# A change to a kernel

A Trainium2 kernel in raw Bass. Each change is traced through the code before it is run; then its result is given, and at the end why.

## The inputs

From the reference program:

~~~python
D_MODEL = 1024
BATCH = 1
SEQ = 1024
DEPTH = 1
DEC_BATCH = 1
DEC_SEQ = 256
PAST_LEN = 128
N_META = 16
HEAD_DIM = 64
N_HEADS = 8
N_KV_HEADS = 2
Q_PER_KV = N_HEADS // N_KV_HEADS
ATTN_W = N_HEADS * HEAD_DIM
KV_W = N_KV_HEADS * HEAD_DIM
REC_W = D_MODEL // 2
REC_BLOCKS = 8
REC_BW = REC_W // REC_BLOCKS
MIX_W = ATTN_W + REC_W
IN_COLS = ATTN_W + 2 * KV_W + 2 * REC_W
CONV_W = 4
CONV_LEFT = 2
RG_C = 8.0
WINDOW = 128
ATTN_BLK = 128
ROT_DIM = HEAD_DIM // 4
ROPE_THETA = 500000.0
N_GROUPS = 4
EXP_PER_GROUP = 8
N_EXPERTS = N_GROUPS * EXP_PER_GROUP
TOP_K = 2
D_EXPERT = D_MODEL // 2
MOE_BLK = 256
EPS = 1e-6
kernel_name = 'hymba_rglru_swa_hier_moe_encoder'
~~~

The reference program's inputs, by name, type and shape:

~~~text
x_prompt: float32 [1, 1024, 1024]
x_sample: float32 [1, 256, 1024]
meta_tokens: float32 [16, 1024]
ln_mix_g: float32 [1, 1024]
w_in: float32 [1, 1024, 1792]
conv_w: float32 [1, 4, 512]
conv_b: float32 [1, 512]
w_rgate_fwd: float32 [1, 8, 64, 64]
b_rgate_fwd: float32 [1, 512]
w_igate_fwd: float32 [1, 8, 64, 64]
b_igate_fwd: float32 [1, 512]
lam_fwd: float32 [1, 512]
w_rgate_bwd: float32 [1, 8, 64, 64]
b_rgate_bwd: float32 [1, 512]
w_igate_bwd: float32 [1, 8, 64, 64]
b_igate_bwd: float32 [1, 512]
lam_bwd: float32 [1, 512]
attn_sink: float32 [1, 8]
g_attn_out: float32 [1, 512]
g_rec_out: float32 [1, 512]
w_out: float32 [1, 1024, 1024]
ln_ffn_g: float32 [1, 1024]
w_router_grp: float32 [1, 1024, 4]
b_router_grp: float32 [1, 4]
w_router_exp: float32 [1, 1024, 32]
b_router_exp: float32 [1, 32]
w_exp_gate: float32 [1, 32, 1024, 512]
w_exp_up: float32 [1, 32, 1024, 512]
w_exp_down: float32 [1, 32, 512, 1024]
ln_final_g: float32 [1024]
~~~

## The kernel

This version passes the check below. Parts that the changes do not touch are left out, as marked.

~~~python
from contextlib import ExitStack, contextmanager
import numpy as np
import concourse.bass as bass
from concourse import mybir
F32 = mybir.dt.float32
F32R = mybir.dt.float32r
I32 = mybir.dt.int32
U32 = mybir.dt.uint32
ALU = mybir.AluOpType
ACT = mybir.ActivationFunctionType
AX = mybir.AxisListType
P = 128
D = 1024
META = 16
SEQS = (1024, 256)
REAL = sum(SEQS)
NB = REAL // P
COLS = META + REAL
KD = D // P
HEADS = 8
# ... lines 21 to 23 left out
FT = REC // P
# ... lines 25 to 27 left out
BANK = 512
EXP = 32
# ... lines 30 to 32 left out
RING = 2
# ... lines 34 to 44 left out
ROWS = REAL + P
ROUT = 40
def done(t):
# ... lines 48 to 54 left out
        def sem(name):
            made.append(ctx.enter_context(nc.semaphore(name)))
            return made[-1]
# ... lines 58 to 63 left out
def encoder(nc, a, out):
    top = ExitStack()
    with top:
        def sem(name):
            return top.enter_context(nc.semaphore(name))
        def dram(name, shape, dt):
            return nc.dram_tensor(name, shape, dt, kind="Internal").ap()
        h2_dram = dram("h2_dram", [ROWS, D], F32)
        u_dram = dram("u_dram", [ROWS, D], F32)
        k_dram = dram("k_dram", [P, 2, 2, META + P + REAL + P], F32R)
        list_dram = dram("list_dram", [(EXP + 1) * LIST, 2], I32)
        table_dram = dram("table_dram", [MAXBLK, FIELDS], I32)
        def keep(name, shape, dt=F32):
            return top.enter_context(nc.sbuf_tensor(name, shape, dt))
        gate1 = keep("gate1", [P, NB])
        gate2 = keep("gate2", [P, NB])
        counts = keep("counts", [P, EXP])
        iota_e = keep("iota_e", [P, EXP])
        ident = keep("ident", [P, P])
        eps_t = keep("eps_t", [P, 1])
        with ExitStack() as mixer:
            def mk(name, shape, dt=F32):
                return mixer.enter_context(nc.sbuf_tensor(name, shape, dt))
            feat = mk("feat", [P, 2 * FT, COLS])
            k_pre = mk("k_pre", [P, COLS])
            v_pre = mk("v_pre", [P, COLS])
            with semaphores(nc) as own:
                project(nc, own, a, feat, k_pre, v_pre, ident, eps_t, iota_e, list_dram, h2_dram, u_dram)
            yg, q_pre = feat[:, 0:FT, :], feat[:, FT:2 * FT, :]
            rstd_rec = mk("rstd_rec", [P, NB])
            v_tok = mk("v_tok", [P, (NB + 2) * P])
            v_meta = mk("v_meta", [P, ATTN])
            wo_hi = mk("wo_hi", [P, KD, D], F32R)
            wo_lo = mk("wo_lo", [P, KD, D], F32R)
            keys(nc, sem, a, k_pre, v_pre, yg, k_dram, v_tok, v_meta, wo_hi, wo_lo, rstd_rec, ident, eps_t)
            rec = yg[:, :, META:COLS]
            mix(nc, sem, a, (k_pre, v_pre), q_pre, rec, rstd_rec, wo_hi, wo_lo, k_dram, v_tok, v_meta, ident, eps_t, iota_e,
                gate1, gate2, counts, h2_dram, u_dram, list_dram)
        table = top.enter_context(nc.sbuf_tensor("table", [1, MAXBLK * FIELDS], I32))
        plan(nc, sem, counts, table, table_dram)
        experts(nc, sem, a, ident, eps_t, table, list_dram, u_dram, h2_dram, out)
def project(nc, sem, a, feat, k_pre, v_pre, ident, eps_t, iota_e, list_dram, h2_dram, u_dram):
    with ExitStack() as ctx:
        def sb(name, shape, dt=F32):
            return ctx.enter_context(nc.sbuf_tensor(name, shape, dt))
        XT = FT
        xr = sb("xr", [P, FT, XRW])
        h_hi = sb("h_hi", [P, KD, COLS], F32R)
        h_lo = sb("h_lo", [P, KD, COLS], F32R)
# ... lines 113 to 120 left out
        xn = [r_g[:, 0:D], i_g[:, 0:D]]
        x_in = [t_g[:, 0:D], h_g[:, 0:D]]
        zeros = a_g[:, 0:D]
        spare_rows = 2 * (EXP + 1) * LIST // P
# ... lines 125 to 131 left out
        ssq = [sb(f"ssq{s}", [P, 1]) for s in range(RING)]
        rms = [sb(f"rms{s}", [P, 1]) for s in range(RING)]
        rstd = [sb(f"rstd{s}", [P, 1]) for s in range(RING)]
# ... lines 135 to 147 left out
        fill_dma = sem("fill_dma")
        eps_set = sem("eps_set")
        squared = sem("squared")
# ... lines 151 to 175 left out
        summed = sem("summed")
# ... lines 177 to 179 left out
        def rows(t):
# ... lines 181 to 190 left out
        def _(sp):
            sp.dma_start(ident[:, :], a["ident"]).then_inc(consts_in, 16)
            sp.dma_start(g_bc, a["ln_mix_g"][0].partition_broadcast(P)).then_inc(consts_in, 16)
            def load_x(t, s):
                sp.wait_ge(xn_done, free(t))
                src = a["meta"] if isinstance(t, int) and t == 0 else a["x"][bass.ds(t * P - P, P), :]
                sp.dma_start(x_in[s][0:rows(t), :], src).then_inc(x_arrived[s], 16)
# ... lines 198 to 203 left out
            sp.dma_start(list_dram.rearrange("(p c) o -> p (c o)", p=P), spare).then_inc(fill_dma, 16)
            sp.dma_start(h2_dram[REAL:ROWS, :], zeros).then_inc(fill_dma, 16)
            sp.dma_start(u_dram[REAL:ROWS, :], zeros).then_inc(fill_dma, 16)
            with sp.Fori(0, 4) as i:
                load_x(2 * i + 2, 0)
                load_x(2 * i + 3, 1)
            load_x(NB, 0)
            def load_w(f, s):
                sp.wait_ge(w_lo_done, free(f))
                sp.dma_start(w_raw[s][:, :, :], a["w_in"][bass.ds(f, 1), :, :, :].rearrange("o p k c -> p (o k) c")
                             ).then_inc(w_arrived[s], 16)
            with sp.Fori(0, XT // 2) as i:
                load_w(2 * i + 2, 0)
                load_w(2 * i + 3, 1)
            with sp.Fori(0, FT) as k:
                sp.wait_ge(gates_done, 4 * k + 1)
                sp.dma_start(gates[:, :, :], a["gates"][bass.ds(k, 1), :, :, :].rearrange("o p g c -> p (o g) c")
# ... lines 221 to 224 left out
        def _(pool):
            pool.memset(zeros, 0.0).then_inc(fills, 1)
            pool.iota(iota_e[:, :], pattern=[[1, EXP]], base=0, channel_multiplier=0,
# ... lines 228 to 232 left out
        def _(act):
# ... lines 234 to 239 left out
            def norm(t, s, round_):
                n = rows(t)
                act.wait_ge(x_arrived[s], 16 * (round_ + 1))
                act.wait_ge(x_turned, free(t))
                act.activation(xn[s][0:n, :], x_in[s][0:n, :], ACT.Square, accum_out=ssq[s][0:n, :]).then_inc(squared, 1)
                act.wait_ge(squared, t + 1)
                act.activation(rms[s][0:n, :], ssq[s][0:n, :], ACT.Sqrt, bias=eps_t[0:n, :], scale=1.0 / D).then_inc(rms_done, 1)
            def hi(t, s):
                n = rows(t)
                act.wait_ge(x_turned, done(t))
                act.activation(h_hi[:, :, bass.ds(col(t), n)],
                               tr[s].rearrange("p b (k c) -> p (b k) c", c=P)[:, :, 0:n], ACT.Copy).then_inc(h_hi_done, 1)
            def split_w(f, s, round_):
# ... lines 253 to 257 left out
                act.activation(w_hi[s][:, :, :], w_raw[s][:, :, :], ACT.Copy).then_inc(w_hi_done, 1)
# ... lines 259 to 287 left out
            norm(NB, 0, NB // 2)
# ... lines 289 to 300 left out
            for f in range(2, XT):
                for c in range(NCH):
                    evacuate(f, f % 2, c, put_xr(f))
                if f == 2:
                    split_w(XT, 0, XT // 2)
            act.wait_ge(lam_step, LAM_STEPS)
            act.wait_ge(fill_dma, 48)
            with act.Fori(0, FT) as k:
                for d in range(2):
                    n, f = 2 * k + d, 2 * k + XT + d
                    put = put_flat(lambda c: one(feat, 2 * k + d, c * CH, (c + 1) * CH))
                    if d == 0:
                        split_w(f + 1, 1, k + XT // 2)
# ... lines 314 to 324 left out
                    if d == 0:
                        act.wait_ge(summed, k + 1)
                    act.activation(t_g[:, :], r_g[:, :], ACT.Tanh, scale=one(decay, k, d, d + 1)).then_inc(ta_done, 1)
                    act.activation(a_g[:, :], r_g[:, :], ACT.Exp, scale=one(ndecay, k, d, d + 1)).then_inc(ta_done, 1)
                    act.wait_ge(ta_done, 3 * n + 2)
                    act.activation(r_g[:, :], a_g[:, :], ACT.Square).then_inc(ta_done, 1)
# ... lines 331 to 333 left out
                    if d == 1:
                        act.wait_ge(proj_out, NCH * (XT + k + 1) + 2)
                        act.activation(one(feat, k, 0, COLS), one(feat, k, 0, COLS), ACT.Gelu_apprx_tanh).then_inc(gelu_done, 1)
# ... lines 337 to 342 left out
        def _(dve):
            dve.memset(eps_t[:, :], EPS).then_inc(eps_set, 1)
# ... lines 345 to 349 left out
            dve.sem_inc(summed, 1)
            dve.sem_inc(conv_done, 1)
            dve.sem_inc(rec_done, 2)
            def norm(t, s):
                n = rows(t)
                dve.wait_ge(rms_done, t + 1)
                dve.reciprocal(rstd[s][0:n, :], rms[s][0:n, :]).then_inc(rstd_done, 1)
                dve.wait_ge(rstd_done, t + 1)
                dve.scalar_tensor_tensor(out=xn[s][0:n, :], in0=x_in[s][0:n, :], scalar=rstd[s][0:n, :],
                                         in1=g_bc[0:n, :], op0=ALU.mult, op1=ALU.mult).then_inc(xn_done, 1)
            def lo(t, s):
                n = rows(t)
                dve.wait_ge(h_hi_done, done(t))
                dst = bass.ds(col(t), n)
                dve.tensor_tensor(h_lo[:, :, dst], tr[s].rearrange("p b (k c) -> p (b k) c", c=P)[:, :, 0:n],
                                  h_hi[:, :, dst].bitcast(F32), ALU.subtract).then_inc(h_lo_done, 1)
            def split_w(f, s):
                dve.wait_ge(w_hi_done, done(f))
                dve.tensor_tensor(w_lo[s][:, :, :], w_raw[s][:, :, :], w_hi[s][:, :, :].bitcast(F32),
                                  ALU.subtract).then_inc(w_lo_done, 1)
# ... lines 370 to 372 left out
            dve.tensor_single_scalar(spare, spare, REAL, ALU.add).then_inc(fills, 1)
# ... lines 374 to 410 left out
            def convolve(ft):
# ... lines 412 to 414 left out
                dve.tensor_scalar(conv, src[0], vec(ft, 0), vec(ft, 4), ALU.mult, ALU.add).then_inc(conv_step, 1)
                for j in range(1, 4):
                    dve.wait_ge(conv_step, 3 * ft + j)
                    dve.scalar_tensor_tensor(out=conv if j < 3 else one(xr, ft, 0, RW), in0=src[j], scalar=vec(ft, j),
                                             in1=conv, op0=ALU.mult, op1=ALU.add).then_inc(conv_step if j < 3 else conv_done, 1)
# ... lines 420 to 424 left out
            with dve.Fori(0, FT) as k:
                for d in range(2):
# ... lines 427 to 429 left out
                    dve.tensor_tensor(i_g[:, :], i_g[:, :], one(xr, k, 0, RW), ALU.mult).then_inc(ix_done, 1)
                    dve.wait_ge(ta_done, 3 * n + 3)
                    dve.scalar_tensor_tensor(out=t_g[:, :], in0=r_g[:, :], scalar=1.0, in1=t_g[:, :],
                                             op0=ALU.add, op1=ALU.mult).then_inc(v_done, 1)
# ... lines 434 to 437 left out
                    dve.tensor_tensor(i_g[:, :], i_g[:, :], r_g[:, :], ALU.mult).then_inc(u_done, 1)
                    dve.wait_ge(u_done, n + 2)
                    dve.wait_ge(a_cut, n + 1)
                    if d == 0:
                        dve.wait_ge(rec_done, 2 * k + 2)
                        dve.tensor_tensor_scan(h_g[:, :], a_g[:, :], i_g[:, :], 0.0, ALU.mult, ALU.add).then_inc(scanned, 1)
                    else:
                        dve.tensor_tensor_scan(t_g[:, ::-1], a_g[:, ::-1], i_g[:, ::-1], 0.0, ALU.mult,
                                               ALU.add).then_inc(scanned, 1)
                dve.wait_ge(scanned, 2 * k + 3)
                dve.tensor_tensor(h_g[:, :], h_g[:, :], t_g[:, :], ALU.add).then_inc(summed, 1)
                dve.wait_ge(summed, k + 2)
                dve.wait_ge(gelu_done, k + 1)
                for lo_, hi_, at in ((META, T0, META), (OFF1 + META, RW, T0)):
                    dst = one(feat, k, at, at + hi_ - lo_)
                    dve.tensor_tensor(dst, dst, h_g[:, lo_:hi_], ALU.mult).then_inc(rec_done, 1)
            split_w(FTILES - 1, 1)
        @block.tensor
        def _(pe):
# ... lines 457 to 460 left out
            def turn(t, s):
                n = rows(t)
                pe.wait_ge(xn_done, done(t))
# ... lines 464 to 476 left out
            def tile(f, s):
                pe.wait_ge(w_lo_done, done(f))
# ... lines 479 to 494 left out
            for c in range(NCH):
                for f in range(2):
                    for ks in (range(0, KD // 2), range(KD // 2, KD)):
# ... lines 498 to 500 left out
                        pe.wait_ge(h_lo_done, done(LAST_ROWS[c]))
                        pe.wait_ge(w_lo_done, done(f))
# ... lines 503 to 512 left out
def keys(nc, sem, a, k_pre, v_pre, yg, k_dram, v_tok, v_meta, wo_hi, wo_lo, rstd_rec, ident, eps_t):
    with ExitStack() as ctx:
        def sb(name, shape, dt=F32):
            return ctx.enter_context(nc.sbuf_tensor(name, shape, dt))
# ... lines 517 to 525 left out
        square = sb("square", [P, FT, REAL])
# ... lines 527 to 558 left out
        def _(sp):
# ... lines 560 to 572 left out
            for part, (k, done) in enumerate(((k_hi, k_hi_done), (k_lo, k_lo_done))):
                sp.wait_ge(done, 1)
                for g in range(2):
                    for rows in (slice(0, HD), slice(HD, P)):
                        sp.dma_start(k_dram[rows, g, part, :].bitcast(F32), k[g * HD:(g + 1) * HD, :].bitcast(F32)).then_inc(k_stored, 16)
# ... lines 578 to 580 left out
        def _(pool):
# ... lines 582 to 589 left out
            pool.tensor_tensor(k_cos[:, :], k_pre[:, :], cos[:, :], ALU.mult).then_inc(k_cos_done, 1)
# ... lines 591 to 651 left out
def mix(nc, sem, a, spare, q_pre, rec, rstd_rec, w_hi, w_lo, k_dram, v_tok, v_meta, ident, eps_t, iota_e,
        gate1, gate2, counts, h2_dram, u_dram, list_dram):
    with ExitStack() as ctx:
        def sb(name, shape, dt=F32):
            return ctx.enter_context(nc.sbuf_tensor(name, shape, dt))
# ... lines 657 to 661 left out
        before = sb("before_sb", [P, P])
# ... lines 663 to 725 left out
        ps_y = [ctx.enter_context(nc.psum_tensor(f"ps_y{s}", [P, BANK], F32)) for s in range(2)]
        ps_x = ctx.enter_context(nc.psum_tensor("ps_x", [P, BANK], F32))
        waited = sem("m_waited")
# ... lines 729 to 791 left out
        def run(eng, step, peeled=2):
# ... lines 793 to 919 left out
        def _(pe):
# ... lines 921 to 946 left out
            def times_v(t):
                pe.wait_ge(meta_out, t + 1)
                pe.matmul(ps_o[:, :], meta_t[:, :], v_meta[:, :], start=True, stop=False, skip_group_check=True)
                for h in range(HEADS):
                    pe.wait_ge(pt_out, HEADS * t + h + 3)
                    for j in range(3):
                        last = h == HEADS - 1 and j == 2
# ... lines 954 to 1030 left out
        def _(act):
            def exponentials(t, heads):
# ... lines 1033 to 1035 left out
                for h in heads:
                    act.activation(probs[:, h, :], probs[:, h, :], ACT.Exp, bias=nmax[:, h:h + 1],
                                   accum_out=rowsum[:, h:h + 1]).then_inc(exp_done, 1)
            def sink_and_rec(t):
# ... lines 1040 to 1044 left out
                act.activation(r_hi[:, :, :], rec[:, :, bass.ds(t * P, P)], ACT.Copy).then_inc(r_hi_done, 1)
            def probs_out(t, heads):
                for h in heads:
# ... lines 1048 to 1050 left out
                    act.activation(probs_t[:, h, :], ps_t[h % 2][:, 0:WIN], ACT.Copy).then_inc(pt_out, 1)
            def meta_copy(t):
                act.wait_ge(meta_turned, t + 1)
                act.activation(meta_t[:, :], ps_o[:, 0:P], ACT.Copy).then_inc(meta_out, 1)
# ... lines 1055 to 1059 left out
            def route(b):
                act.wait_ge(route_step, ROUTE_STEPS * b + AT_NGTOP)
                act.activation(gexp[:, :], logits[:, 0:4], ACT.Exp, bias=ngtop[:, :], accum_out=gsum[:, :]).then_inc(gexp_done, 1)
# ... lines 1063 to 1070 left out
            def attn_rms(b):
# ... lines 1072 to 1075 left out
                act.activation(junk[:, :], attn_o[:, :], ACT.Square, accum_out=ssq_a[:, :]).then_inc(ssq_a_done, 1)
                act.wait_ge(ssq_a_done, b + 1)
                act.wait_ge(rstd_a_done, b) if not isinstance(b, int) or b > 0 else None
                act.activation(rms_a[:, :], ssq_a[:, :], ACT.Sqrt, bias=eps_t[:, :], scale=1.0 / ATTN).then_inc(rms_a_done, 1)
            def attn_split(b):
                act.wait_ge(y_done, 4 * b) if not isinstance(b, int) or b > 0 else None
                act.wait_ge(ao_turned, b + 1)
                act.activation(a_hi[:, :, :], ps_t[0][:, :].rearrange("p (k c) -> p k c", c=P), ACT.Copy).then_inc(a_hi_done, 1)
            def h2_rms(b, s):
# ... lines 1085 to 1089 left out
                act.activation(u[:, :], xh[s][:, :], ACT.Square, accum_out=ssq_h[:, :]).then_inc(ssq_h_done, 1)
                act.wait_ge(ssq_h_done, b + 1)
                act.wait_ge(rstd_h_done, b) if not isinstance(b, int) or b > 0 else None
                act.activation(rms_h[:, :], ssq_h[:, :], ACT.Sqrt, bias=eps_t[:, :], scale=1.0 / D).then_inc(rms_h_done, 1)
# ... lines 1094 to 1120 left out
        def _(dve):
# ... lines 1122 to 1128 left out
            def rope_q(t, s):
                dve.wait_ge(q_swapped, 16 * len(ROTATED) * (t + 1))
                dve.wait_ge(tables_in[s], tables_of(t, s))
                dve.tensor_tensor(q_sin[:, :].rearrange("p (h c) -> p h c", c=P), q_alt[:, :].rearrange("p (h c) -> p h c", c=P),
                                  sin[s][:, :].unsqueeze(1).to_broadcast([P, 4, P]), ALU.mult).then_inc(q_sin_done, 1)
                dve.wait_ge(q_sin_done, t + 1)
                dve.wait_ge(q_cos_done, t + 1)
                dve.tensor_tensor(q_cos[:, :], q_cos[:, :], q_sin[:, :], ALU.add).then_inc(q_summed, 1)
# ... lines 1137 to 1142 left out
            def softmax_max(t, s, heads):
                for h in heads:
# ... lines 1145 to 1152 left out
                    dve.tensor_tensor_reduce(probs[:, h, :], ps_sc[h % 2][:, 0:KEYS], mask[s][:, :], HD ** -0.5, sink[:, h:h + 1],
                                             ALU.add, ALU.max, smax[:, h:h + 1]).then_inc(scaled, 1)
                h = heads[-1]
                dve.wait_ge(scaled, HEADS * t + h + 3)
                dve.tensor_scalar(nmax[:, h - 3:h + 1], smax[:, h - 3:h + 1], -1.0, None, ALU.mult).then_inc(nmax_done, 1)
            def sink_diff(t):
                dve.wait_ge(nmax_done, 2 * t + 2)
                dve.wait_ge(sink_e_done, t) if not isinstance(t, int) or t > 0 else None
                dve.tensor_tensor(sink_d[:, :], sink[:, :], nmax[:, :], ALU.add).then_inc(sink_d_done, 1)
# ... lines 1162 to 1200 left out
            def attn_split(b):
                dve.wait_ge(a_hi_done, b + 1)
                dve.wait_ge(y_done, 4 * b) if not isinstance(b, int) or b > 0 else None
                dve.tensor_tensor(a_lo[:, :, :], ps_t[0][:, :].rearrange("p (k c) -> p k c", c=P), a_hi[:, :, :].bitcast(F32),
                                  ALU.subtract).then_inc(a_lo_done, 1)
# ... lines 1206 to 1209 left out
            def residual(b, s, part, i):
# ... lines 1211 to 1217 left out
                dve.scalar_tensor_tensor(out=xh[s][:, half(i)], in0=ps_y[i][:, :], scalar=factor, in1=xh[s][:, half(i)],
                                         op0=ALU.mult, op1=ALU.add).then_inc(y_read, 1)
            def ffn_norm(b, s):
# ... lines 1221 to 1224 left out
                dve.scalar_tensor_tensor(out=u[:, :], in0=xh[s][:, :], scalar=rstd_h[:, 0:1], in1=g_ffn[:, :],
                                         op0=ALU.mult, op1=ALU.mult).then_inc(u_done, 1)
# ... lines 1227 to 1246 left out
            def attn_output(t):
# ... lines 1248 to 1250 left out
                dve.tensor_tensor(den[:, :], rowsum[:, :], sink_e[:, :], ALU.add).then_inc(den_done, 1)
# ... lines 1252 to 1259 left out
                dve.tensor_tensor(attn_o[:, :].rearrange("p (h c) -> p h c", c=HD), ps_o[:, :].rearrange("p (h c) -> p h c", c=HD),
                                  rden[:, :].unsqueeze(2).to_broadcast([P, HEADS, HD]), ALU.mult).then_inc(ao_done, 1)
            def step(t, b1, b2, s):
# ... lines 1263 to 1275 left out
                if b2 is not None:
                    route(b2)
                if b1 is not None:
                    residual(b1, 1 - s, 1, 0)
                    residual(b1, 1 - s, 1, 1)
                if b2 is not None:
                    place(b2, s)
                if t is not None and has_next(t):
                    rope_q(t + 1, 1 - s)
                if b1 is not None:
                    ffn_norm(b1, 1 - s)
                if t is not None and has_next(t):
                    split_q(t + 1)
            rope_q(0, 0)
            split_q(0)
            dve.wait_ge(sink_in, 16)
# ... lines 1292 to 1297 stand in the diff
            return ctx.enter_context(nc.sbuf_tensor(name, shape, dt))
        ones = sb("p_ones", [P, EXP])
        blocks_i = sb("blocks_i", [P, EXP], I32)
        blocks = sb("blocks", [P, EXP])
        block_end = sb("block_end", [P, EXP])
        n_col = sb("n_col", [P, 1])
        before_n = sb("before_n", [P, EXP])
        weighed = sb("weighed", [P, EXP])
# ... lines 1306 to 1310 left out
        row_i = sb("row_i", [P, FIELDS], I32)
# ... lines 1312 to 1322 left out
        def _(dve):
# ... lines 1324 to 1338 left out
            then(dve.tensor_tensor(offset[:, :], n_col[:, :], n_blocks[:, :], ALU.subtract))
            then(dve.tensor_scalar(row[:, 0:1], n_experts[:, :], float(EXP - 1), None, ALU.min))
            then(dve.tensor_scalar(real[:, :], n_experts[:, :], float(EXP), None, ALU.is_lt))
            then(dve.scalar_tensor_tensor(out=row[:, 2:3], in0=offset[:, :], scalar=0.0, in1=real[:, :],
                                          op0=ALU.is_equal, op1=ALU.mult))
            then(dve.tensor_scalar(offset[:, :], offset[:, :], float(P), None, ALU.mult))
            then(dve.tensor_tensor(offset[:, :], offset[:, :], real[:, :], ALU.mult))
            then(dve.scalar_tensor_tensor(out=row[:, 1:2], in0=n_experts[:, :], scalar=float(LIST), in1=offset[:, :],
                                          op0=ALU.mult, op1=ALU.add))
            then(dve.tensor_scalar(row[:, 3:4], block_end[:, EXP - 1:EXP], -2.0, None, ALU.add))
# ... lines 1349 to 1351 left out
        def _(sp):
            sp.wait_ge(step, PLAN_STEPS)
            sp.dma_start(table_dram, row_i[0:MAXBLK, :]).then_inc(table_out, 16)
            sp.wait_ge(table_out, 16)
            sp.dma_start(table[:, :], table_dram.rearrange("(o n) c -> o (n c)", o=1)).then_inc(table_in, 16)
            sp.wait_ge(table_in, 16)
def experts(nc, sem, a, ident, eps_t, table, list_dram, u_dram, h2_dram, out):
    with ExitStack() as ctx:
        def sb(name, shape, dt=F32):
            return ctx.enter_context(nc.sbuf_tensor(name, shape, dt))
        KG, KDN = 4, 2
        CHUNK = KG * FE
        def chunks(name, dt=F32):
            return [sb(f"{name}{c}", [P, CHUNK], dt) for c in range(2)]
        raw_g, raw_u, raw_d = chunks("raw_g"), chunks("raw_u"), chunks("raw_d")
        g_hi, u_hi, d_hi = chunks("g_hi", F32R), chunks("u_hi", F32R), chunks("d_hi", F32R)
# ... lines 1368 to 1373 stand in the diff
        silu = sb("silu", [P, FE])
        hid = sb("hid", [P, FE])
        h_hi = sb("hid_hi", [P, FT, P], F32R)
# ... lines 1377 to 1387 stand in the diff
        ps_x = ctx.enter_context(nc.psum_tensor("ps_ex", [P, 2, BANK], F32))
        ps_h = ctx.enter_context(nc.psum_tensor("ps_eh", [P, FE], F32))
        waited = sem("e_waited")
        waited_sp = sem("e_waited_sp")
        g_arrived = [sem(f"e_g_arrived{c}") for c in range(2)]
        u_arrived = [sem(f"e_u_arrived{c}") for c in range(2)]
        d_arrived = [sem(f"e_d_arrived{c}") for c in range(2)]
        g_hi_done, u_hi_done, d_hi_done = sem("e_g_hi_done"), sem("e_u_hi_done"), sem("e_d_hi_done")
        g_lo_done, u_lo_done, d_lo_done = sem("e_g_lo_done"), sem("e_u_lo_done"), sem("e_d_lo_done")
        g_used, u_used, d_used = sem("e_g_used"), sem("e_u_used"), sem("e_d_used")
        ix_x_in = sem("e_ix_x_in")
        ix_y_in = sem("e_ix_y_in")
        ix0_in = sem("e_ix0_in")
        y_listed = sem("e_y_listed")
# ... lines 1402 to 1410 left out
        y_out = sem("e_y_out")
        y_added = sem("e_y_added")
        g_in = sem("c_g_in")
        z_in = [sem(f"c_z_in{b}") for b in range(NB)]
        squared = sem("c_squared")
        rms_done = sem("c_rms_done")
# ... lines 1417 to 1422 stand in the diff
        block = ctx.enter_context(nc.Block())
        def field(eng, n, c, top):
            at = FIELDS * n + c
            where = slice(at, at + 1) if isinstance(n, int) else bass.ds(at, 1)
            return eng.value_load(table[0:1, where], min_val=0, max_val=top)
        def is_new(eng, m):
            return field(eng, m, 2, 1)
        def blocks_less_2(eng):
            return eng.value_load(table[0:1, 3:4], min_val=EXP - 2, max_val=MOSTBLK - 2)
        @block.sync
        def _(sp):
            def load(weights, k, e, c, kind):
                raw, arrived = kind[0], kind[3]
                src = weights[bass.ds(e, 1), :, :].rearrange("o (c p k) f -> c p (o k f)", p=P, k=k)[c]
                sp.dma_start(raw[c][:, :], src).then_inc(arrived[c], 16)
            def load_new(m, weights, k, kind):
                e, new = field(sp, m, 0, EXP - 1), is_new(sp, m)
                lo_done, arrived = kind[5], kind[3]
                for c in range(2):
                    sp.wait_ge(lo_done, 2 * m - 1 + c)
                    sp.sem_inc(waited_sp, 1)
                    with sp.If(new > 0):
                        load(weights, k, e, c, kind)
                    with sp.If(new < 1):
                        sp.sem_inc(arrived[c], 16)
            at = field(sp, 0, 1, EXP * LIST)
            sp.dma_start(ix_x[:, :], list_dram[bass.ds(at, P), :]).then_inc(ix0_in, 16)
            sp.dma_start(ix_y[:, :], list_dram[bass.ds(at, P), :]).then_inc(ix0_in, 16)
            for weights, k, kind in ((a["w_gate"], KG, gates), (a["w_up"], KG, ups), (a["w_down"], KDN, downs)):
# ... lines 1452 to 1454 left out
            sp.dma_start(g_final[:, :], a["ln_final_g"][0].partition_broadcast(P)).then_inc(g_in, 16)
            load_new(1, a["w_gate"], KG, gates)
            load_new(1, a["w_up"], KG, ups)
            load_new(2, a["w_gate"], KG, gates)
# ... lines 1459 to 1469 stand in the diff
            for b in range(NB):
                sp.wait_ge(normed, b + 1)
                sp.dma_start(out[b * P:(b + 1) * P, :], z[b]).then_inc(stored, 16)
            sp.wait_ge(stored, 16 * NB)
        @block.gpsimd
        def _(pool):
            def list_of(m, dst, done):
                at = field(pool, m, 1, EXP * LIST)
                pool.dma_start(dst[:, :], list_dram[bass.ds(at, P), :]).then_inc(done, 16)
            def list_x(m):
                pool.wait_ge(x_in, 16 * m)
                pool.sem_inc(waited, 1)
                list_of(m, ix_x, ix_x_in)
            def list_y(m):
                pool.wait_ge(y_added, 16 * m)
                pool.sem_inc(waited, 1)
                list_of(m, ix_y, ix_y_in)
                pool.wait_ge(ix_y_in, 16 * m)
                pool.sem_inc(y_listed, 1)
            def gather(m):
                if isinstance(m, int) and m == 0:
                    pool.wait_ge(ix0_in, 32)
                else:
                    pool.wait_ge(ix_x_in, 16 * m)
                    pool.wait_ge(x_turned, m)
# ... lines 1495 to 1504 stand in the diff
            for m in range(1, 3):
                list_x(m)
# ... lines 1507 to 1522 stand in the diff
            pe.sem_inc(y_out, 1)
            pe.sem_inc(h_lo_done, 1)
            def turn_x(m):
# ... lines 1526 to 1528 left out
                for c in range(2):
                    for k in range(KG):
                        mm = pe.transpose(ps_x[:, c, k * P:(k + 1) * P], x[:, c * FE + k:(c + 1) * FE:KG], ident[:, :])
                mm.then_inc(x_turned, 1)
            def product(ps, n, kind):
                hi, lo, lo_done, used = kind[1], kind[2], kind[5], kind[6]
                for c in range(2):
                    pe.wait_ge(lo_done, 2 * n + c + 1)
                    for k in range(KG):
                        for j, (xs, w) in enumerate(((x_hi, hi), (x_hi, lo), (x_lo, hi))):
# ... lines 1539 to 1541 left out
            def gate(n):
                pe.wait_ge(x_lo_done, n + 1)
                if not isinstance(n, int) or n > 0:
                    pe.wait_ge(silu_done, n)
                product(ps_g, n, gates)
            def up(n):
                if not isinstance(n, int) or n > 0:
                    pe.wait_ge(hid_done, n)
                product(ps_u, n, ups)
            def turn_hid(m):
                pe.wait_ge(hid_done, m + 1)
                pe.wait_ge(h_lo_done, m + 1)
                for c in range(2):
                    for k in range(KDN):
# ... lines 1556 to 1570 stand in the diff
            turn_x(0)
            gate(0)
# ... lines 1573 to 1586 stand in the diff
                raw, hi, arrived, hi_done, used = kind[0], kind[1], kind[3], kind[4], kind[6]
                for c in range(2):
                    act.wait_ge(arrived[c], 16 * m + 16)
                    if not isinstance(m, int) or m > 0:
                        act.wait_ge(used, 2 * m - 1 + c)
                    act.activation(hi[c][:, :], raw[c][:, :], ACT.Copy).then_inc(hi_done, 1)
# ... lines 1593 to 1602 left out
            def x_split(m):
                act.wait_ge(x_turned, m + 1)
                act.activation(x_hi[:, :, :], ps_x[:, :, :].rearrange("p b (k c) -> p (b k) c", c=P), ACT.Copy).then_inc(x_hi_done, 1)
            def silu_of(n):
                act.wait_ge(g_used, 2 * n + 2)
                if not isinstance(n, int) or n > 0:
                    act.wait_ge(hid_done, n)
                act.activation(silu[:, :], ps_g[:, :], ACT.Silu).then_inc(silu_done, 1)
# ... lines 1611 to 1621 stand in the diff
            silu_of(0)
            split_new(1, gates)
            x_split(1)
# ... lines 1625 to 1646 stand in the diff
                raw, hi, lo, hi_done, lo_done = kind[0], kind[1], kind[2], kind[4], kind[5]
                for c in range(2):
                    dve.wait_ge(hi_done, 2 * m + c + 1)
                    dve.tensor_tensor(lo[c][:, :], raw[c][:, :], hi[c][:, :].bitcast(F32), ALU.subtract).then_inc(lo_done, 1)
# ... lines 1651 to 1660 left out
            def x_split(m):
                dve.wait_ge(x_hi_done, m + 1)
                dve.tensor_tensor(x_lo[:, :, :], ps_x[:, :, :].rearrange("p b (k c) -> p (b k) c", c=P),
                                  x_hi[:, :, :].bitcast(F32), ALU.subtract).then_inc(x_lo_done, 1)
            def hidden(n):
                dve.wait_ge(u_used, 2 * n + 2)
                dve.wait_ge(silu_done, n + 1)
                if not isinstance(n, int) or n > 0:
                    dve.wait_ge(hid_turned, n)
                dve.tensor_tensor(hid[:, :], ps_u[:, :], silu[:, :], ALU.mult).then_inc(hid_done, 1)
            def hid_split(m):
                dve.wait_ge(h_hi_done, m + 1)
                dve.tensor_tensor(h_lo[:, :, :], ps_h[:, :].rearrange("p (k c) -> p k c", c=P), h_hi[:, :, :].bitcast(F32),
                                  ALU.subtract).then_inc(h_lo_done, 1)
            split(0, gates)
            x_split(0)
            split(0, ups)
            split_new(1, gates)
            hidden(0)
            x_split(1)
# ... lines 1681 to 1701 stand in the diff
        w = w.reshape(KD, P, -1)
        q = [np.r_[h * HD:(h + 1) * HD, (h + 4) * HD:(h + 5) * HD] for h in range(4)]
        k, v, *rec = (np.arange(c, c + P) for c in range(ATTN, w.shape[2], P))
# ... lines 1705 to 1708 left out
    gates = np.zeros((FT, P, 4, P), f)
    for g, name in enumerate(("w_rgate_fwd", "w_igate_fwd", "w_rgate_bwd", "w_igate_bwd")):
# ... lines 1711 to 1715 left out
    router = np.zeros((D, ROUT), f)
# ... lines 1717 to 1734 left out
    last = (SEQS[0] // P - 1, NB - 1)
# ... lines 1736 to 1739 left out
    before = (np.arange(P)[:, None] < np.arange(P)[None, :]).astype(f)
# ... lines 1741 to 1775 left out
~~~

## The check

Each version is built for the chip and then run in the instruction-level simulator with its race detector on. The run must end, and the outputs must be finite and agree with the reference within bounds. A version can fail by a data race, a semaphore race, a deadlock, NaN or inf, wrong values, a read of memory that it has not written, or a refusal by the build. The simulator fills memory that was never written with NaN and refuses most reads of bytes that still belong to an earlier tile. The race detector takes semaphore waits and drains, with what follows from them, as order. Queue order serves between TensorE's matmuls and transposes, except in the row-tile case below; on another engine it does not order a compute instruction's write after an earlier compute instruction's read, whatever the distance. It also counts as data races, when nothing orders them, two engines on one PSUM bank and 32-partition quadrant, reads included; two matmuls from different row tiles of one tiling mode into one bank and quadrant; and two Pool instructions in which different Q7 cores both read or both write the same 16 partitions, the cores being counted from each operand's start partition. A wait on an engine's compute instruction covers its earlier compute instructions. Most reads of SBUF or PSUM bytes last written under another tensor's name are refused, padding included.

## Change 1, to the kernel above

~~~diff
--- before.py
+++ after.py
@@ -1292,6 +1292,7 @@
             dve.wait_ge(cleared, 4)
             run(dve, step)
 PLAN_STEPS = 18
+EARLY = 4
 def plan(nc, sem, counts, table, table_dram):
     with ExitStack() as ctx:
         def sb(name, shape, dt=F32):
@@ -1368,6 +1369,8 @@
         g_lo, u_lo, d_lo = chunks("g_lo", F32R), chunks("u_lo", F32R), chunks("d_lo", F32R)
         ix_x = sb("ix_x", [P, 2], I32)
         ix_y = sb("ix_y", [P, 2], I32)
+        ix_a = sb("ix_a", [P, 2], I32)
+        ix_b = sb("ix_b", [P, 2], I32)
         x = sb("ex", [P, D])
         x_hi = sb("ex_hi", [P, KD, P], F32R)
         x_lo = sb("ex_lo", [P, KD, P], F32R)
@@ -1377,11 +1380,14 @@
         h_lo = sb("hid_lo", [P, FT, P], F32R)
         y = sb("y_sb", [P, D])
         g_final = sb("g_final", [P, D])
-        ssq = sb("c_ssq", [P, NB])
-        rms = sb("c_rms", [P, NB])
-        rstd = sb("c_rstd", [P, NB])
-        z = [t[:, i * D:(i + 1) * D] for t in (*raw_g, *raw_u, *raw_d) for i in range(2)][0:NB]
-        square = x
+        ssq = sb("c_ssq", [P, NB + 2])
+        rms = sb("c_rms", [P, NB + 2])
+        rstd = sb("c_rstd", [P, NB + 2])
+        z = [t[:, i * D:(i + 1) * D] for t in (*raw_g, *raw_u) for i in range(2)]
+        z += [sb(f"cz{b}", [P, D])[:, :] for b in range(len(z), NB)]
+        z_a = sb("z_a", [P, D])[:, :]
+        z_b = sb("z_b", [P, D])[:, :]
+        square = sb("c_square", [P, D])
         ps_g = ctx.enter_context(nc.psum_tensor("ps_g", [P, FE], F32))
         ps_u = ctx.enter_context(nc.psum_tensor("ps_u", [P, FE], F32))
         ps_y = ctx.enter_context(nc.psum_tensor("ps_ey", [P, 2, BANK], F32))
@@ -1417,6 +1423,14 @@
         rstd_done = sem("c_rstd_done")
         normed = sem("c_normed")
         stored = sem("c_stored")
+        tail_listed = sem("e_tail_listed")
+        a_in = sem("c_a_in")
+        b_in = sem("c_b_in")
+        b_summed = sem("c_b_summed")
+        a_stored = sem("c_a_stored")
+        b_stored = sem("c_b_stored")
+        l_hi_done = sem("e_l_hi_done")
+        l_lo_done = sem("e_l_lo_done")
         gates = (raw_g, g_hi, g_lo, g_arrived, g_hi_done, g_lo_done, g_used)
         ups = (raw_u, u_hi, u_lo, u_arrived, u_hi_done, u_lo_done, u_used)
         downs = (raw_d, d_hi, d_lo, d_arrived, d_hi_done, d_lo_done, d_used)
@@ -1459,11 +1473,18 @@
             load_new(2, a["w_up"], KG, ups)
             load_new(1, a["w_down"], KDN, downs)
             most = blocks_less_2(sp)
-            with sp.Fori(0, most) as i:
+            with sp.Fori(0, most - 1) as i:
                 load_new(i + 3, a["w_gate"], KG, gates)
                 load_new(i + 3, a["w_up"], KG, ups)
                 load_new(i + 2, a["w_down"], KDN, downs)
-            sp.wait_ge(y_added, 16 * most + 32)
+            last = field(sp, most + 1, 0, EXP - 1)
+            for c in range(2):
+                sp.wait_ge(d_lo_done, 2 * most + 1 + c)
+                sp.sem_inc(waited_sp, 1)
+                load(a["w_down"], KDN, last, c, downs)
+            sp.wait_ge(g_lo_done, 2 * most + 4)
+            sp.wait_ge(u_lo_done, 2 * most + 4)
+            sp.wait_ge(y_added, 16 * most)
             sp.sem_inc(waited_sp, 1)
             for b in range(NB):
                 sp.dma_start(z[b], h2_dram[b * P:(b + 1) * P, :]).then_inc(z_in[b], 16)
@@ -1495,10 +1516,10 @@
                 pool.sem_inc(waited, 1)
                 pool.indirect_dma_start(x[:, :], None, u_dram, bass.IndirectOffsetOnAxis(ap=ix_x[:, 0:1], axis=0)
                                         ).then_inc(x_in, 16)
-            def add_to_h2(m):
+            def add_to_h2(m, ix):
                 pool.wait_ge(y_out, m + 2)
                 pool.sem_inc(waited, 1)
-                pool.indirect_dma_start(h2_dram, bass.IndirectOffsetOnAxis(ap=ix_y[:, 0:1], axis=0), y[:, :], None,
+                pool.indirect_dma_start(h2_dram, bass.IndirectOffsetOnAxis(ap=ix[:, 0:1], axis=0), y[:, :], None,
                                         compute_op=ALU.add).then_inc(y_added, 16)
             gather(0)
             pool.sem_inc(y_listed, 1)
@@ -1507,16 +1528,32 @@
                 gather(m)
             list_x(3)
             most = blocks_less_2(pool)
-            with pool.Fori(0, most) as i:
+            with pool.Fori(0, most - 1) as i:
                 gather(i + 3)
-                add_to_h2(i)
+                add_to_h2(i, ix_y)
                 list_x(i + 4)
                 list_y(i + 1)
-            add_to_h2(most)
-            list_y(most + 1)
-            add_to_h2(most + 1)
-            pool.wait_ge(y_added, 16 * most + 32)
-            pool.wait_ge(ix_x_in, 16 * most + 48)
+            list_of(most, ix_a, tail_listed)
+            list_of(most + 1, ix_b, tail_listed)
+            add_to_h2(most - 1, ix_y)
+            pool.wait_ge(tail_listed, 32)
+            add_to_h2(most, ix_a)
+            pool.wait_ge(y_added, 16 * most + 16)
+            pool.sem_inc(waited, 1)
+            for ix, rows, done in ((ix_b, z_b, b_in), (ix_a, z_a, a_in)):
+                pool.indirect_dma_start(rows, None, h2_dram, bass.IndirectOffsetOnAxis(ap=ix[:, 0:1], axis=0)).then_inc(done, 16)
+            pool.wait_ge(stored, 16 * NB)
+            pool.wait_ge(normed, NB + 1)
+            pool.sem_inc(waited, 1)
+            pool.indirect_dma_start(out, bass.IndirectOffsetOnAxis(ap=ix_a[:, 0:1], axis=0), z_a, None,
+                                    bounds_check=REAL - 1, oob_is_err=False).then_inc(a_stored, 16)
+            pool.wait_ge(a_stored, 16)
+            pool.wait_ge(normed, NB + 2)
+            pool.sem_inc(waited, 1)
+            pool.indirect_dma_start(out, bass.IndirectOffsetOnAxis(ap=ix_b[:, 0:1], axis=0), z_b, None,
+                                    bounds_check=REAL - 1, oob_is_err=False).then_inc(b_stored, 16)
+            pool.wait_ge(b_stored, 16)
+            pool.wait_ge(ix_x_in, 16 * most + 32)
             pool.sem_inc(waited, 1)
         @block.tensor
         def _(pe):
@@ -1556,15 +1593,15 @@
                         mm = pe.transpose(ps_h[:, (c * KDN + k) * P:(c * KDN + k + 1) * P],
                                           hid[:, c * 2 * P + k:(c + 1) * 2 * P:KDN], ident[:, :])
                 mm.then_inc(hid_turned, 1)
-            def down(m):
+            def down(m, ready, need, his, los):
                 pe.wait_ge(h_lo_done, m + 2)
                 pe.wait_ge(y_out, m + 1)
                 for c in range(2):
-                    pe.wait_ge(d_lo_done, 2 * m + c + 1)
+                    pe.wait_ge(ready, need + c)
                     for k in range(KDN):
                         for i in range(2):
                             cols = slice(k * D + i * BANK, k * D + (i + 1) * BANK)
-                            for j, (h, w) in enumerate(((h_hi, d_hi), (h_hi, d_lo), (h_lo, d_hi))):
+                            for j, (h, w) in enumerate(((h_hi, his), (h_hi, los), (h_lo, his))):
                                 mm = pe.matmul(ps_y[:, i, :], h[:, c * KDN + k, :], w[c][:, cols],
                                                start=(c == 0 and k == 0 and j == 0), stop=(c == 1 and k == KDN - 1 and j == 2))
                     mm.then_inc(d_used, 1)
@@ -1573,14 +1610,18 @@
             up(0)
             turn_x(1)
             most = blocks_less_2(pe)
-            with pe.Fori(0, most + 1) as i:
+            with pe.Fori(0, most) as i:
                 gate(i + 1)
                 turn_hid(i)
                 up(i + 1)
                 turn_x(i + 2)
-                down(i)
+                down(i, d_lo_done, 2 * i + 1, d_hi, d_lo)
+            gate(most + 1)
+            turn_hid(most)
+            down(most, d_lo_done, 2 * most + 1, d_hi, d_lo)
+            up(most + 1)
             turn_hid(most + 1)
-            down(most + 1)
+            down(most + 1, l_lo_done, 1, g_hi, g_lo)
         @block.scalar
         def _(act):
             def split(m, kind):
@@ -1611,11 +1652,15 @@
             def hid_split(m):
                 act.wait_ge(hid_turned, m + 1)
                 act.activation(h_hi[:, :, :], ps_h[:, :].rearrange("p (k c) -> p k c", c=P), ACT.Copy).then_inc(h_hi_done, 1)
-            def y_from_psum(m):
+            def y_from_psum(m, ix):
                 act.wait_ge(d_used, 2 * m + 2)
-                act.wait_ge(y_listed, m + 1)
+                if ix is ix_y:
+                    act.wait_ge(y_listed, m + 1)
+                else:
+                    act.wait_ge(tail_listed, 32)
+                    act.wait_ge(y_added, 16 * m)
                 act.activation(y[:, :], ps_y[:, :, :].rearrange("p b c -> p (b c)"), ACT.Copy,
-                               scale=ix_y[:, 1:2].bitcast(F32)).then_inc(y_out, 1)
+                               scale=ix[:, 1:2].bitcast(F32)).then_inc(y_out, 1)
             split(0, gates)
             x_split(0)
             split(0, ups)
@@ -1625,22 +1670,40 @@
             split_new(1, ups)
             split(0, downs)
             most = blocks_less_2(act)
-            with act.Fori(0, most + 1) as i:
+            with act.Fori(0, most) as i:
                 silu_of(i + 1)
                 hid_split(i)
                 split_new(i + 2, gates)
                 x_split(i + 2)
                 split_new(i + 2, ups)
-                y_from_psum(i)
+                y_from_psum(i, ix_y)
                 split_new(i + 1, downs)
-            hid_split(most + 1)
-            y_from_psum(most + 1)
-            for b in range(NB):
-                act.wait_ge(z_in[b], 16)
-                act.wait_ge(squared, b) if b else None
-                act.activation(square[:, :], z[b], ACT.Square, accum_out=ssq[:, b:b + 1]).then_inc(squared, 1)
+            def root(b):
                 act.wait_ge(squared, b + 1)
                 act.activation(rms[:, b:b + 1], ssq[:, b:b + 1], ACT.Sqrt, bias=eps_t[:, :], scale=1.0 / D).then_inc(rms_done, 1)
+            def square_of(b, rows):
+                act.wait_ge(squared, b) if b else None
+                act.activation(square[:, :], rows, ACT.Square, accum_out=ssq[:, b:b + 1]).then_inc(squared, 1)
+                root(b)
+            def square_z(b):
+                act.wait_ge(z_in[b], 16)
+                square_of(b, z[b])
+            silu_of(most + 1)
+            hid_split(most)
+            for c in range(2):
+                act.wait_ge(d_arrived[c], 16 * most + 32)
+                act.wait_ge(g_used, 2 * most + 4)
+                act.activation(g_hi[c][:, :], raw_d[c][:, :], ACT.Copy).then_inc(l_hi_done, 1)
+            y_from_psum(most, ix_a)
+            for b in range(EARLY):
+                square_z(b)
+            hid_split(most + 1)
+            for b in range(EARLY, NB):
+                square_z(b)
+            act.wait_ge(a_in, 16)
+            square_of(NB, z_a)
+            act.wait_ge(b_summed, 1)
+            square_of(NB + 1, z_b)
         @block.vector
         def _(dve):
             def split(m, kind):
@@ -1681,21 +1744,41 @@
             split_new(1, ups)
             split(0, downs)
             most = blocks_less_2(dve)
-            with dve.Fori(0, most + 1) as i:
+            with dve.Fori(0, most) as i:
                 hid_split(i)
                 split_new(i + 2, gates)
                 hidden(i + 1)
                 x_split(i + 2)
                 split_new(i + 2, ups)
                 split_new(i + 1, downs)
-            hid_split(most + 1)
-            dve.wait_ge(g_in, 16)
-            for b in range(NB):
+            def last_down(c):
+                dve.wait_ge(l_hi_done, c + 1)
+                dve.tensor_tensor(g_lo[c][:, :], raw_d[c][:, :], g_hi[c][:, :].bitcast(F32), ALU.subtract).then_inc(l_lo_done, 1)
+            def norm(b, rows):
                 dve.wait_ge(rms_done, b + 1)
                 dve.reciprocal(rstd[:, b:b + 1], rms[:, b:b + 1]).then_inc(rstd_done, 1)
                 dve.wait_ge(rstd_done, b + 1)
-                dve.scalar_tensor_tensor(out=z[b], in0=z[b], scalar=rstd[:, b:b + 1], in1=g_final[:, :],
+                dve.scalar_tensor_tensor(out=rows, in0=rows, scalar=rstd[:, b:b + 1], in1=g_final[:, :],
                                          op0=ALU.mult, op1=ALU.mult).then_inc(normed, 1)
+            hid_split(most)
+            last_down(0)
+            last_down(1)
+            dve.wait_ge(g_in, 16)
+            for b in range(EARLY // 2):
+                norm(b, z[b])
+            hidden(most + 1)
+            for b in range(EARLY // 2, EARLY):
+                norm(b, z[b])
+            hid_split(most + 1)
+            for b in range(EARLY, NB - 1):
+                norm(b, z[b])
+            dve.wait_ge(b_in, 16)
+            dve.wait_ge(d_used, 2 * most + 4)
+            dve.scalar_tensor_tensor(out=z_b, in0=ps_y[:, :, :].rearrange("p b c -> p (b c)"), scalar=ix_b[:, 1:2].bitcast(F32),
+                                     in1=z_b, op0=ALU.mult, op1=ALU.add).then_inc(b_summed, 1)
+            norm(NB - 1, z[NB - 1])
+            norm(NB, z_a)
+            norm(NB + 1, z_b)
 def layouts(i):
     f = np.float32
     def feature_tiles(w):
~~~

### Trace

1. Hunks in order.
- `EARLY = 4` is added.
- `ix_a`, `ix_b` [P,2] are added.
- `ssq`, `rms`, `rstd` grow to NB+2 = 12 columns. `z` covers `raw_g` and `raw_u` (8 slots) plus `cz8`, `cz9`. `z_a`, `z_b` and a separate `c_square` are added.
- Eight semaphores are added.
- SP: the loop has `most - 1` trips. An unconditional last `w_down` load follows, then waits on `g_lo_done`, `u_lo_done` and `y_added` (now 16·most), then the ten `h2_dram` loads.
- Pool: `add_to_h2` takes `ix`, and the loop is shorter. Tail lists, one last add, two gathers from `h2_dram` and two scatters into `out` follow.
- PE: `down` takes its semaphore and weights. The loop has `most` trips, and the tail is unrolled.
- ACT and DVE: the loops have `most` trips. Tail block most+1 uses `g_hi`/`g_lo` for its down weights, and norms are interleaved.

2. Space. Chunks are 2048 fp32 = 8 KiB; 18 of them are 144 KiB. `x`, `x_hi`, `x_lo`, `y`, `g_final` add 20 KiB. `silu`, `hid`, `h_hi`, `h_lo` add 8 KiB. The five new [P,D] buffers add 20 KiB. That makes 192 KiB plus small tensors, against about 208 KiB usable by the Trainium skill's SBUF page. It is not near the limit. No PSUM tensor is added.

3. Do x and its lists still count? Take most = 30. Pool gathers 0, 1, 2, then i+3 for i = 0..28, so up to 31 = most+1. `list_x` ends at 32, which waits `x_in` 512 and gets 32 gathers. `ix_x_in` then totals 16·32 = 512 = 16·most+32, the new final wait. PE turns x 0, 1, then 2..31; ACT and DVE split the same set. These counts agree.

4. Y lists. `y_listed` starts at 1 and gains 29 from `list_y(1..29)`, giving 30. `y_from_psum(i, ix_y)` for i = 29 waits 30. For block 30, `ix_a` is used after `tail_listed` 32, which needs both tail DMAs in full, and after `y_added` 480, so `y` is free. One add is in flight at a time, so 480 cannot be met by other increments.

5. Weights. `load_new` brings gates and ups to m = 31 and downs to m = 30. The last down load waits `d_lo_done` 61 and 62, the two chunks of split 30. ACT then waits `d_arrived[c]` 16·32 = 512, one more than m = 30's 496. The bodies of `split_new` are left out; its counting protocol is unchanged.

6. May ACT overwrite `g_hi` while something reads it? It waits `g_used` 2·30+4 = 64, i.e. after `gate(31)`; PE waited there on `g_lo_done`, so DVE's split has ended too. `last_down` writes `g_lo` after `l_hi_done`, which carries that order. `down(31)` waits `l_lo_done` 1 then 2. Chunk layout is right: the load uses KDN, 2·1024 = 2048 columns.

7. Deadlock in the tail? PE runs `gate(31)`, then `turn_hid(30)`. ACT `silu_of(31)` follows gate(31), then `hid_split(30)`. DVE `hid_split(30)` raises `h_lo_done` to 32, which `down(30)` needs. DVE's `last_down` needs ACT's copies, whose waits are already satisfiable. Norms 0 and 1 need ACT's squares, which need `y_from_psum(30)`, from `down(30)`. `hidden(31)` needs `up(31)` and `hid_turned` 31, both reached before PE blocks at `turn_hid(31)`. No cycle appears.

8. `h_hi` overwrite: ACT `hid_split(31)` waits `hid_turned` 32. PE issued `down(30)` before that transpose, and by the Trainium skill's tensor page matmuls complete in program order, so `down(30)` has read `h_hi`. For `ps_y`, `down(31)` waits `y_out` 32, after ACT's copy of block 30. DVE then reads it after `d_used` 64.

9. The new sum takes `ps_y` as its only PSUM input, with `z_b` and the `ix_b` scalar in SBUF: legal. `z_b` is written by its gather before `b_in` 16; `ix_b` arrives under `tail_listed`, which Pool awaited before that gather. Spare `h2_dram` rows were zeroed in `project`. ACT reads `z_b` only after `b_summed`.

10. Output. SP stores z under `normed` b+1. Pool scatters `z_a` after `stored` 160 and `normed` 11, then `z_b` after `a_stored` and `normed` 12. A token in both blocks is written last by `z_b`, which holds both sums, so the final values are right. The spare indices from REAL up fall outside `bounds_check=REAL - 1` and are dropped.

11. Is `h2_dram` safe when SP loads z? The removed wait was 16·most+32, after every add. The new one is `sp.wait_ge(y_added, 16 * most)`, 480, covering adds 0..29. SP then reads `h2_dram[b * P:(b + 1) * P, :]`, altogether rows 0..1279.

12. What holds add 30 back? `add_to_h2(most, ix_a)` waits `tail_listed` 32 and `y_out` 32. `y_out` 32 comes from `y_from_psum(30, ix_a)`, which waits `d_used` 62, `tail_listed` 32 and `y_added` 480. None mentions `z_in`; ACT calls `square_z(0)`, with its `z_in` wait, only afterwards. So both the ten loads and the accumulating scatter are released by `y_added` 480 and run unordered.

13. Do the bytes overlap? Block 30's list holds tokens routed to its expert, with indices below 1280, each in one of the ten loaded row groups. The scatter reads and writes those rows while SP reads them. Different queues give no order: the Trainium skill's DMA page leaves only the completion semaphore. The later `z_a` patch makes the values harmless without ordering the accesses. Only an empty block would use just spare rows, and nothing makes block 30 empty.

14. Other `h2_dram` accesses close: both gathers wait `y_added` 496, and the last block is never added in DRAM.

15. Weighing: counts, slots and final values hold. The one fault is the unordered read of `h2_dram` by the z loads beside add `most`, present on every schedule as a missing order. The remaining doubt is how finely the detector follows indirect DMA rows. The forecast is a data race in DRAM.

Verdict before the run: it fails with a data race (chance of passing: 27 in 100).

### Result

The version failed with a data race.

~~~text
RaceCondition: Single-core race (core 0)
WRITE(h2_dram) without proper synchronization with prior op READ(h2_dram) that updates c_z_in0 to 16, but this WRITE only waited on c_z_in0 >= 0 since its last clear or decrement (9 increments before that are not counted). Both are SDMA packets (numbered per (queue, engine) ring, over the whole run, in the order their producers registered them): prior is packets on HWDGE queue of SP (qSPDynamicHW) engines 0,1,2,3,4,5,6,7,8,9,10,11,12,13,14,15 (#365 on engine 0); current is packet #181 on SWDGE queue 0 (qPoolDynamic) engine 0: different DMA queues, and nothing but a waited semaphore orders pack [cut]
Prior Instruction I-6045 :  SP DMACopy out=[dt.float32@raw_g0_set:[[2048, 128], [1, 1024]]] in=[dt.float32@h2_dram_set:[[1024, 128], [1, 1024]]] queue=qSPDynamicHW mode=Copy oob_is_err=True cce_op=AluOpType.bypass single_packet=False ant_dge_precooked=True  update:S[c_z_in0]+=16
Current Instruction I-6295 :  PL DMACopy out=[dt.float32@h2_dram_set:[[1024, 1408], [1, 1024]]] in=[dt.float32@y_sb_set:[[1024, 128], [1, 1024]], dt.int32@ix_a_set:[[2, 128], [1, 1]], R[Pool_last_index_6293]] queue=qPoolDynamic mode=Copy oob_is_err=True cce_op=AluOpType.add single_packet=False ant_dge_precooked=False  update:S[e_y_added]+=16
~~~

## Trying a fix

Steps 11 to 13 found this. I-6045 is the load of z[0] into raw_g0; I-6295 is add_to_h2(most, ix_a), whose wait on c_z_in0 stands at 0. The message is cut after "pack". Pool must await all ten z_in, which keeps the loads early.

~~~diff
--- before.py
+++ after.py
@@ -1538,4 +1538,6 @@
             add_to_h2(most - 1, ix_y)
             pool.wait_ge(tail_listed, 32)
+            for b in range(NB):
+                pool.wait_ge(z_in[b], 16)
             add_to_h2(most, ix_a)
             pool.wait_ge(y_added, 16 * most + 16)
~~~

Each z_in[b] receives exactly one DMA's 16, so the ten waits put every z load before the accumulate. The loads need y_added 16 * most and the splits that SP waits for before them, none of which depends on add most, so no cycle appears. The gathers for z_a and z_b still follow that add and supply its rows. The main risk is another fault that the first one hid, in the indirect scatters into out or the reuse of g_hi and g_lo. Chance of passing: 85 in 100.

The patched version passed the check.

The run confirms that with the ten `z_in` waits the accesses to `h2_dram` are ordered and no other fault shows; the patched version was not run on a chip. The patch cures the fault: the rows of `ix_a` are known only at run time, so in this patch all ten loads are awaited. It gives up the overlap of those loads with add `most` and with the two gathers that follow. The loads still start at `y_added` 480, before that add.

## Why change 1 failed

The rule is that only a waited semaphore orders packets on different DMA queues, and the Trainium skill's DMA page names the completion semaphore as the order that a kernel author has. Before the change, `sp.wait_ge(y_added, 16 * most + 32)` held the z loads until every add had landed.

On a chip the code of the failing version shows no wrong final value: the z loads only read, and each real row that add 30 touches is rewritten in `out` from `z_a`, gathered after `y_added` 496 and scattered after `stored`, or later from `z_b`. Only the checker objects; not run.

The trace in hindsight. The forecast was right. Steps 11 to 13 decided it, and they hold. So do the recounts: 32 gathers make 512, `y_out` 32, `d_used` 62, `normed` 11 and 12, and 192 KiB of large tensors. Step 13's remark that the `z_a` patch leaves the values harmless is borne out by the code.

The result shows that the detector counted this scatter and this load as overlapping. It does not settle how finely indirect rows are followed: the message prints the scatter's destination as all 1408 rows of `h2_dram`, but it compares packets.

Step 5, and the try's statement that the splits do not depend on add `most`, lean on the left-out bodies of `split_new`. Step 10's dropped spare rows rest on `oob_is_err=False` for the indices above `REAL - 1`. Step 1 miscounts Pool's tail: after the loop there are two adds, `add_to_h2(most - 1, ix_y)` and `add_to_h2(most, ix_a)`, not one; steps 11 and 12 count them rightly. The trace named no second fault, and the patched version passed with nothing else mended.

To carry over. When a final read of a DRAM tensor is moved ahead of the last accumulating DMAs into it, check that each remaining add is ordered after those reads, directly or through other waits, or touches other bytes; a later patch that corrects the values does not order the accesses.
